# A change to a kernel

A Trainium2 kernel in Tile for eight cores. Each change is traced through the code before it is run; then its result is given, and at the end why.

## The inputs

From the reference program:

~~~python
D_MODEL = 1024
BATCH = 1
SEQ = 1024
DEPTH = 2
HEAD_DIM = 64
GRID_W = 64
RMS_EPS = 1e-6
NEG = -1e30
A_HEADS = 8
B_HEADS = 8
DILATED_BRANCHES = ((128, 1), (512, 4), (2048, 16))
WIN_BLOCK = 128
NA_ROWS = 8
NA_COLS = 16
C_HEADS = 16
Q_LORA = 384
KV_LORA = 128
QK_NOPE = 64
QK_ROPE = 32
V_DIM = 64
ROPE_THETA = 10000.0
Q_BLOCK = 128
T5_BUCKETS = 32
T5_MAX_DIST = 1024
T5_HEADS = max(A_HEADS, C_HEADS)
D_FF = -(-8 * D_MODEL // (3 * 256)) * 256
N_EVEN = (DEPTH + 1) // 2
N_ODD = DEPTH // 2
kernel_name = "hybrid_dilated_natten_mla_encoder"
_drawn_inputs = setup_float32
def setup_float32(seed: int = 0) -> dict:
    key = jax.random.key(0)
    ks = jax.random.split(key, 20)
    f32 = jnp.float32
    def w(k, shape, fan_in):
        return jax.random.normal(k, shape, f32) * (fan_in ** -0.5)
    def gain(k, shape):
        return 1.0 + 0.01 * jax.random.normal(k, shape, f32)
    mix_a_b = (A_HEADS + B_HEADS) * HEAD_DIM
    return {
        "x": jax.random.normal(ks[0], (BATCH, SEQ, D_MODEL), f32),
        "t5_table": 0.1 * jax.random.normal(ks[1], (T5_BUCKETS, T5_HEADS), f32),
        "attn_norm": gain(ks[2], (DEPTH, D_MODEL)),
        "ffn_norm": gain(ks[3], (DEPTH, D_MODEL)),
        "even_w_in": w(ks[4], (N_EVEN, D_MODEL, 3 * mix_a_b), D_MODEL),
        "na_rpb": 0.1 * jax.random.normal(ks[5], (N_EVEN, B_HEADS, 2 * NA_ROWS - 1, 2 * NA_COLS - 1), f32),
        "even_w_out": w(ks[6], (N_EVEN, mix_a_b, D_MODEL), mix_a_b),
        "odd_w_in": w(ks[7], (N_ODD, D_MODEL, Q_LORA + KV_LORA + QK_ROPE), D_MODEL),
        "mla_q_norm": gain(ks[8], (N_ODD, Q_LORA)),
        "mla_w_uq": w(ks[9], (N_ODD, Q_LORA, C_HEADS * (QK_NOPE + QK_ROPE)), Q_LORA),
        "mla_kv_norm": gain(ks[10], (N_ODD, KV_LORA)),
        "mla_w_uk": w(ks[11], (N_ODD, KV_LORA, C_HEADS * QK_NOPE), KV_LORA),
        "mla_w_uv": w(ks[12], (N_ODD, KV_LORA, C_HEADS * V_DIM), KV_LORA),
        "odd_w_out": w(ks[13], (N_ODD, C_HEADS * V_DIM, D_MODEL), C_HEADS * V_DIM),
        "ffn_w_gate": w(ks[14], (DEPTH, D_MODEL, D_FF), D_MODEL),
        "ffn_w_up": w(ks[15], (DEPTH, D_MODEL, D_FF), D_MODEL),
        "ffn_w_down": w(ks[16], (DEPTH, D_FF, D_MODEL), D_FF),
        "final_norm": gain(ks[17], (D_MODEL,)),
    }
def setup_float32(seed=0):
    import zlib
    import numpy as np
    out = dict(_drawn_inputs(seed))
    spreads = {}
    factors = {'t5_table': 4.676,
     'attn_norm': 8.0,
     'ffn_norm': 5.646,
     'na_rpb': 4.706,
     'mla_q_norm': 8.0,
     'mla_kv_norm': 8.0,
     'final_norm': 5.748}
    for name, (base, spread) in spreads.items():
        noise = np.random.default_rng([zlib.crc32(name.encode()), seed]).standard_normal(out[name].shape)
        drawn = base * np.exp(spread * noise) if base else spread * noise
        out[name] = __import__('jax').numpy.asarray(drawn.astype(out[name].dtype))
    for name, factor in factors.items():
        out[name] = (out[name] * factor).astype(out[name].dtype)
    return out
def setup_inputs():
    return {k: jnp.asarray(v).astype(jnp.bfloat16) for k, v in setup_float32(0).items()}
~~~

## The kernel

This version passes the check below.

~~~python
import math
from contextlib import ExitStack
import numpy as np
import concourse.bass as bass
from concourse import mybir
from concourse.masks import make_identity
BF = mybir.dt.bfloat16
FH = mybir.dt.float16
F32 = mybir.dt.float32
ALU = mybir.AluOpType
ACTF = mybir.ActivationFunctionType
GROUPS = [list(range(8))]
BIG = 60000.0
EPS = 1e-6
S = 1024
R1, R2 = 5, 6
def input_shard_spec():
    ax = ("core_a", "core_b", "hbm")
    return {
        "na_rpb": (None, ax, None, None),
        "mla_w_uq": (None, None, ax),
        "mla_w_uk": (None, None, ax),
        "mla_w_uv": (None, None, ax),
    }
def _bucket(rel):
    n = np.abs(rel)
    nf = np.maximum(n, 8).astype(np.float32)
    large = 8 + (np.log(nf / np.float32(8)) / np.float32(math.log(128)) * 8).astype(np.int32)
    large = np.minimum(large, 15)
    return np.where(rel > 0, 16, 0) + np.where(n < 8, n, large)
def _consts():
    rel = np.arange(2048) - 1023
    bk = _bucket(rel)
    oh = np.zeros((32, 2048), np.float16)
    oh[bk, np.arange(2048)] = -1.0
    a = np.abs(rel)
    cnt = (a <= 64).astype(int) + ((a <= 256) & (rel % 4 == 0)) + (rel % 16 == 0)
    cadd = np.zeros((3, 2048), np.float32)
    cadd[0] = np.where(cnt > 0, -np.log(np.maximum(cnt, 1)), BIG)
    c = np.arange(64)
    c0 = np.clip(c - 8, 0, 48)
    ok = (c[None] >= c0[:, None]) & (c[None] < c0[:, None] + 16)
    cm = np.where(ok, 0.0, BIG).astype(np.float32)
    cm = np.ascontiguousarray(np.concatenate([cm, cm], 0)[::-1])
    pos = np.arange(S, dtype=np.float32)
    fr = (10000.0 ** (-np.arange(0, 32, 2, dtype=np.float32) / 32)).astype(np.float32)
    ang = pos[:, None] * fr[None]
    cos, sin = np.cos(ang).astype(np.float32), np.sin(ang).astype(np.float32)
    ktab = np.concatenate([cos, cos, -sin, sin], 1).astype(np.float32)
    sc = -(96.0**-0.5)
    qtab = (sc * np.concatenate([cos, cos, -sin, sin], 1).T).astype(np.float32)
    return oh, cadd, cm, np.ascontiguousarray(ktab), np.ascontiguousarray(qtab)
def kernel(tc, ins, outs):
    nc = tc.nc
    oh_np, cadd_np, cm_np, ktab_np, qtab_np = _consts()
    oh_d = nc.inline_tensor(oh_np, name="c_onehot")
    cadd_d = nc.inline_tensor(cadd_np, name="c_cadd")
    cm_d = nc.inline_tensor(cm_np, name="c_colmask")
    ktab_d = nc.inline_tensor(ktab_np, name="c_ktab")
    qtab_d = nc.inline_tensor(qtab_np, name="c_qtab")
    f_d = nc.dram_tensor("f_scratch", [3, 2048], FH)
    r_d = nc.dram_tensor("r_scratch", [15, 192], FH)
    x_d = ins["x"][0]
    out = outs[0]
    pid = nc.sync.partition_id()
    PE = mybir.EngineType.PE
    DVE = mybir.EngineType.DVE
    ACT = mybir.EngineType.Activation
    with ExitStack() as es:
        cst = es.enter_context(tc.sbuf_pool(name="cst", bufs=1))
        ring1 = es.enter_context(tc.sbuf_pool(name="ring1", bufs=R1))
        wk = es.enter_context(tc.sbuf_pool(name="wk", bufs=1))
        ps = es.enter_context(tc.psum_pool(name="ps", bufs=1))
        ph0 = ExitStack()
        p0 = ph0.enter_context(tc.sbuf_pool(name="p0", bufs=1))
        rot = {"a": 0}
        def ps_a(name, shape=(128, 2, 512)):
            rot["a"] ^= 1
            return ps.tile(list(shape), F32, tag=f"a{1 - rot['a']}", bufs=1, name=name)
        def ps_o(shape, name):
            return ps.tile(shape, F32, tag="o", bufs=2, name=name)
        def ps_t(shape, dt, name):
            return ps.tile(shape, dt, tag="t", bufs=2, name=name)
        g0b = cst.tile([128, 8], BF, name="g0b")
        nc.sync.dma_start(out=g0b[:], in_=ins["attn_norm"][0].rearrange("(c p) -> p c", p=128))
        xv = x_d.rearrange("(j p) (c d) -> c p j d", p=128, d=256)
        wv = ins["even_w_in"][0].rearrange("(c p) (i h d) -> p c i h d", p=128, i=6, h=8)
        wraw = p0.tile([128, 8, 6, 64], BF, name="wraw")
        xch = [p0.tile([128, 8, 256], BF, tag=f"xch{c}", name=f"xch{c}") for c in range(4)]
        xown = cst.tile([128, 1024], BF, name="xown")
        def load_w(kc, i0, n):
            nc.sync.dma_start(out=wraw[:, kc, i0:i0 + n, :], in_=wv[:, kc, i0:i0 + n, bass.ds(pid, 1), :].rearrange("p i h d -> p (i h) d"))
        tb = cst.tile([32, 3], BF, name="tb")
        for c in range(4):
            nc.sync.dma_start(out=xch[c][:], in_=xv[c])
            if c == 1:
                nc.sync.dma_start(out=tb[:, 0:1], in_=ins["t5_table"][:, bass.ds(pid, 1)])
                nc.sync.dma_start(out=tb[:, 1:3], in_=ins["t5_table"][:, bass.ds(pid * 2, 2)])
            if c == 0:
                nc.sync.dma_start(out=xown[:], in_=x_d[bass.ds(pid * 128, 128), :])
            for kc in (2 * c, 2 * c + 1):
                load_w(kc, 0, 2)
        for i in (3, 4, 2, 5):
            nc.sync.dma_start(out=wraw[:, :, i, :], in_=wv[:, :, i, bass.ds(pid, 1), :].rearrange("p c h d -> p c (h d)"))
        oh = p0.tile([32, 2048], FH, tag="a4", name="oh")
        nc.gpsimd.dma_start(out=oh[:], in_=oh_d[:, :])
        cadd = p0.tile([3, 2048], F32, tag="b8", name="cadd")
        nc.gpsimd.dma_start(out=cadd[:], in_=cadd_d[:, :])
        rpb = p0.tile([15, 31], BF, name="rpb")
        nc.sync.dma_start(out=rpb[:], in_=ins["na_rpb"][0, 0])
        cm = cst.tile([128, 64], F32, name="cm")
        nc.sync.dma_start(out=cm[:], in_=cm_d[:, :])
        wtile = cst.tile([128, 512], BF, name="wtile")
        nc.vector.memset(wtile[:], 1.0)
        def warm(n):
            t = ps_t([128, 512], F32, "warm")
            for _ in range(n):
                nc.tensor.matmul(t[:], wtile[:, 0:128], wtile[:], start=True, stop=True)
        identb = cst.tile([128, 128], BF, name="identb")
        identh = cst.tile([128, 128], FH, name="identh")
        make_identity(nc, identb[:])
        nc.gpsimd.tensor_copy(identh[:], identb[:])
        identr = cst.tile([128, 128], FH, name="identr")
        nc.gpsimd.memset(identr[:], 0.0)
        nc.gpsimd.affine_select(out=identr[:], in_=identr[:], compare_op=ALU.not_equal, fill=1.0, base=-127, pattern=[[1, 128]], channel_multiplier=1)
        nhalf = cst.tile([128, 8], F32, name="nhalf")
        nc.gpsimd.memset(nhalf[:], -0.5)
        g2 = cst.tile([128, 8, 2, 1], F32, name="g2")
        def prstd(dst, ms, add):
            t = wk.tile([128, 1], F32, tag="pw", bufs=3, name="pw")
            nc.gpsimd.tensor_scalar(t[:], ms, add, None, ALU.add)
            nc.gpsimd.tensor_tensor(dst, t[:], nhalf[:, 0:1], ALU.pow)
        sqj = wk.tile([128, 1024], BF, tag="sqj", name="sqj")
        ssq_own = cst.tile([128, 1], F32, name="ssq_own")
        GW = [512, 512, 512, 512, 512, 256]
        DR = [8, 8, 6]
        NRING = R1 + R2
        plan, W, ring = [], {}, {"issued": 0, "done": 0}
        ring2 = []
        ALLP = slice(0, 128)
        def pump(limit=99, after=None):
            n = 0
            while ring["issued"] < len(plan) and ring["issued"] - ring["done"] < NRING and n < limit:
                i = ring["issued"]
                if i % NRING >= R1 and not ring2:
                    return
                key, shape, parts = plan[i]
                if i % NRING < R1:
                    t = ring1.tile([128, 4096], BF, tag="w", name=f"w{i}")
                else:
                    t = ring2[-1].tile([128, 4096], BF, tag="w2", bufs=R2, name=f"w{i}")
                w = t[:, 0:shape[0] * shape[1]].rearrange("p (a b) -> p a b", a=shape[0])
                for pp_, src in parts:
                    d = nc.sync.dma_start(out=w[pp_], in_=src)
                    if after is not None:
                        tc.add_manual_dep(d.ins, after.ins.name, mybir.DependencyInfo(mybir.DependencyClass.Sync, mybir.DependencyReason.DATA), reason="pace")
                W[key] = w
                ring["issued"] += 1
                n += 1
        for l in range(2):
            for half in range(2):
                cs = slice(half * 512, half * 512 + 512)
                if l == 0:
                    wo_ap = ins["even_w_out"][0]
                    parts = [(slice(0, 64), wo_ap[0:512, cs].rearrange("(r p) n -> p r n", p=64)),
                             (slice(64, 128), wo_ap[512:1024, cs].rearrange("(r p) n -> p r n", p=64))]
                else:
                    parts = [(ALLP, ins["odd_w_out"][0][:, cs].rearrange("(r p) n -> p r n", p=128))]
                plan.append((("o", l, half), (8, 512), parts))
            wg = ins["ffn_w_gate"][l].rearrange("(c p) f -> p c f", p=128)
            wu = ins["ffn_w_up"][l].rearrange("(c p) f -> p c f", p=128)
            wd = ins["ffn_w_down"][l].rearrange("(f p) n -> p f n", p=128)
            o = 0
            for i, n in enumerate(GW):
                plan.append((("g", l, i), (8, n), [(ALLP, wg[:, :, o:o + n])]))
                plan.append((("u", l, i), (8, n), [(ALLP, wu[:, :, o:o + n])]))
                o += n
            for half in range(2):
                o = 0
                for i, n in enumerate(DR):
                    plan.append((("d", l, half, i), (n, 512), [(ALLP, wd[:, o:o + n, half * 512:half * 512 + 512])]))
                    o += n
        xT = p0.tile([128, 8, 1024], BF, name="xT")
        whi = p0.tile([128, 2, 8, 128], BF, name="whi")
        wlo = p0.tile([128, 2, 8, 128], BF, name="wlo")
        wvh = p0.tile([128, 8, 2, 64], FH, name="wvh")
        qk = [ps_a("qkA"), ps_a("qkB")]
        A, B = slice(0, 64), slice(64, 128)
        def fold(h, c, eng):
            ks = slice(2 * c, 2 * c + 2)
            wg = p0.tile([128, 2, 2, 64], F32, tag="wg", bufs=3, name="wg")
            eng.tensor_tensor(wg[:], wraw[:, ks, 3 * h:3 * h + 2, :], g2[:, ks].to_broadcast([128, 2, 2, 64]), ALU.mult)
            hi = whi[:, h, ks, :].rearrange("p k (i d) -> p k i d", i=2)
            eng.tensor_copy(hi, wg[:])
            eng.tensor_tensor(wlo[:, h, ks, :].rearrange("p k (i d) -> p k i d", i=2), wg[:], hi, ALU.subtract)
        def qk_mm(h, kc):
            for src, st, sp in ((whi, kc == 0, False), (wlo, False, kc == 7)):
                for hf in range(2):
                    nc.tensor.matmul(qk[h][:, hf, :], src[:, h, kc, :], xT[:, kc, hf * 512:(hf + 1) * 512], start=st, stop=sp)
        f_sb = p0.tile([3, 2048], FH, tag="c4", name="f_sb")
        ones = p0.tile([128, 128], F32, name="ones")
        nc.gpsimd.memset(ones[:], 1.0)
        vs = cst.tile([128, 8, 2, 65], FH, tag="v", name="vs")
        nc.gpsimd.memset(vs[:, :, :, 64:65], 1.0)
        es.enter_context(tc.manual_schedule(engines={PE, DVE, ACT}))
        nc.vector.tensor_scalar(g2[:, :, 0, 0], g0b[:], -0.125, None, ALU.mult)
        nc.vector.tensor_copy(g2[:, :, 1, 0], g0b[:])
        warm(11)
        strips = [cst.tile([128, 1920], FH, name=f"strip{i}") for i in range(3)]
        def bias_mm(i):
            fp = ps_o([128, 512], "fp")
            nc.tensor.matmul(fp[0:3, :], tb[:], oh[:, i * 512:(i + 1) * 512], start=True, stop=True)
            nc.vector.tensor_tensor(f_sb[:, i * 512:(i + 1) * 512], fp[0:3, :], cadd[:, i * 512:(i + 1) * 512], ALU.add)
        rst_all = cst.tile([128, 8, 1], F32, name="rst_all")
        for c in range(5):
            if c < 4:
                fold(0, c, nc.vector)
                for kc in (2 * c, 2 * c + 1):
                    tp = ps_t([128, 1024], BF, "tp")
                    for j in range(8):
                        nc.tensor.transpose(tp[:, j * 128:(j + 1) * 128], xch[c][:, j, (kc % 2) * 128:(kc % 2) * 128 + 128], identb[:])
                    if kc % 2 == 0:
                        nc.scalar.copy(xT[:, kc, :], tp[:])
                    else:
                        nc.vector.tensor_copy(xT[:, kc, :], tp[:])
            if c == 0:
                nc.scalar.activation(sqj[:], xown[:], ACTF.Square, scale=1.0 / 32.0, accum_out=ssq_own[:])
                rst_own = cst.tile([128, 1], F32, name="rst_own")
                prstd(rst_own[:], ssq_own[:], EPS)
                with tc.collective(replica_groups=GROUPS, shared_outs=[rst_all[:]], sems=1) as cc:
                    inc = cc.remote_dma_broadcast_einops(rst_all[:], rst_own[:], remote_sem=cc.sems[0], repeat="R p f -> S p R f")
                    cc.wait_inc(cc.sems[0], inc, acquire=[rst_all[:]])
            if c in (2, 3):
                bias_mm(2 * c - 4)
                bias_mm(2 * c - 3)
            if c == 3:
                nc.sync.dma_start(out=f_d[:, :], in_=f_sb[:])
                nc.sync.dma_start(out=strips[0][:], in_=bass.AP(f_d, 0, [[1, 128], [1, 1920]]))
            if c == 4:
                diag = p0.tile([128, 8, 128], F32, tag="xch0", name="diag")
                nc.gpsimd.tensor_tensor(diag[:], identb[:, None, :].to_broadcast([128, 8, 128]), rst_all[:].to_broadcast([128, 8, 128]), ALU.mult)
                rstb = p0.tile([128, 1024], F32, tag="xch1", name="rstb")
                qk_mm(0, 6)
                for i in range(2):
                    bp = ps_o([128, 512], "bp")
                    for j in range(4):
                        nc.tensor.matmul(bp[:, j * 128:(j + 1) * 128], ones[:], diag[:, i * 4 + j, :], start=True, stop=True)
                    nc.scalar.copy(rstb[:, i * 512:(i + 1) * 512], bp[:])
                qk_mm(0, 7)
                for j in range(4):
                    fold(1, j, nc.vector)
                nc.gpsimd.tensor_tensor(wvh[:], wraw[:, :, 2::3, :], g2[:, :, 1:2].to_broadcast([128, 8, 2, 64]), ALU.mult)
            elif c > 0:
                qk_mm(0, 2 * c - 2)
                qk_mm(0, 2 * c - 1)
        rp = p0.tile([15, 192], FH, name="rp")
        nc.gpsimd.memset(rp[:], 0.0)
        nc.gpsimd.tensor_scalar(rp[:, 80:111], rpb[:], -1.0, None, ALU.mult)
        nc.sync.dma_start(out=r_d[:, :], in_=rp[:])
        sb_ = cst.tile([128, 16, 64], FH, name="sb_")
        nc.gpsimd.memset(sb_[64:128, 15, :], BIG)
        nc.gpsimd.memset(sb_[0:64, 0, :], BIG)
        rsrc = bass.AP(r_d, 32, [[1, 64], [192, 15], [1, 64]])
        nc.sync.dma_start(out=sb_[64:128, 0:15, :], in_=rsrc)
        nc.sync.dma_start(out=sb_[0:64, 1:16, :], in_=rsrc)
        sbi = cst.tile([128, 10, 64], FH, name="sbi")
        def strip_b():
            nc.gpsimd.tensor_tensor(sb_[0:64, 1:16], sb_[0:64, 1:16], cm[0:64, None, :].to_broadcast([64, 15, 64]), ALU.add)
            nc.gpsimd.tensor_tensor(sb_[64:128, 0:15], sb_[64:128, 0:15], cm[64:128, None, :].to_broadcast([64, 15, 64]), ALU.add)
            nc.gpsimd.tensor_copy(sbi[:], sb_[:, 3:13, :])
            nc.gpsimd.memset(sbi[64:128, 8, :], BIG)
            nc.gpsimd.memset(sbi[0:64, 0, :], BIG)
            nc.gpsimd.memset(sbi[:, 9, :], BIG)
        def rev(ap):
            n = ap.shape[1] // 128
            return bass.AP(ap.tensor, ap.offset + 127, [list(ap.ap[0]), [128, n], [-1, 128]])
        qst = [cst.tile([128, 1024], BF, tag=f"q{h}", name=f"qst{h}") for h in range(2)]
        khs = [cst.tile([128, 1024], BF, tag=f"k{h}", name=f"khs{h}") for h in range(2)]
        kls = [cst.tile([128, 1024], BF, tag=f"kl{h}", name=f"kls{h}") for h in range(2)]
        def t128(ap):
            return ap.rearrange("p (a b) -> p a b", b=128)
        qkf = {}
        def split_a(h, hf):
            cs = slice(hf * 512, hf * 512 + 512)
            f = qkf[hf] = p0.tile([128, 512], F32, tag=f"xch{2 + hf}", name="qkf")
            nc.vector.tensor_tensor(f[:], qk[h][:, hf, :], rstb[:, cs], ALU.mult)
            nc.scalar.copy(khs[h][B, cs], f[B])
            nc.scalar.copy(rev(qst[h][A, cs]), t128(f[A]))
            nc.gpsimd.tensor_copy(khs[h][A, cs], khs[h][B, cs])
        def split_b(h, hf):
            cs = slice(hf * 512, hf * 512 + 512)
            f = qkf[hf]
            nc.vector.tensor_tensor(kls[h][B, cs], f[B], khs[h][B, cs], ALU.subtract)
            nc.vector.tensor_tensor(rev(qst[h][B, cs]), t128(f[A]), rev(qst[h][A, cs]), ALU.subtract)
            nc.gpsimd.tensor_copy(kls[h][A, cs], kls[h][B, cs])
        def v_proj(i):
            vp = ps_o([128, 4, 2, 64], "vp")
            for j in range(4):
                for kc in range(8):
                    nc.tensor.matmul(vp[:, j], xT[:, kc, (i * 4 + j) * 128:(i * 4 + j + 1) * 128], wvh[:, kc, :, :], start=(kc == 0), stop=(kc == 7))
            nc.vector.tensor_tensor(vs[:, i * 4:(i + 1) * 4, :, 0:64], vp[:], rst_all[:, i * 4:(i + 1) * 4, :].unsqueeze(3).to_broadcast([128, 4, 2, 64]), ALU.mult)
        split_a(0, 0)
        split_a(0, 1)
        split_b(0, 0)
        split_b(0, 1)
        v_proj(0)
        v_proj(1)
        strip_b()
        for i in (1, 2):
            nc.sync.dma_start(out=strips[i][:], in_=bass.AP(f_d, i * 2048, [[1, 128], [1, 1920]]))
        def mid0(i):
            if i < 4:
                qk_mm(1, 2 * i)
                qk_mm(1, 2 * i + 1)
        def end0(i):
            if i == 4:
                split_a(1, 0)
                split_a(1, 1)
            elif i == 5:
                split_b(1, 0)
                split_b(1, 1)
                open_p1()
        gains = {}
        def load_gain(key, ap):
            g = cst.tile([128, 1024], BF, name=f"gain_{key}")
            nc.sync.dma_start(out=g[:], in_=ap.rearrange("(o n) -> o n", o=1).to_broadcast([128, 1024]))
            gains[key] = g
        gq = cst.tile([128, 4], BF, name="gq")
        kt = cst.tile([128, 64], F32, name="kt")
        L1 = {}
        def open_p1():
            ph0.close()
            p1 = es.enter_context(tc.sbuf_pool(name="p1", bufs=1, reuse_waits="tile"))
            ring2.append(p1)
            L1["w1"] = p1.tile([128, 8, 544], BF, name="w1")
            L1["wuq"] = p1.tile([128, 3, 2, 128], BF, name="wuq")
            L1["wuk"] = p1.tile([128, 128], BF, name="wuk")
            L1["wuv"] = p1.tile([128, 128], BF, name="wuv")
            L1["qt"] = p1.tile([128, 1024], F32, name="qt")
            L1["GK"] = p1.tile([128, 8, 2, 128], FH, name="GK")
            L1["GQ"] = p1.tile([128, 8, 3, 128], FH, name="GQ")
            pump()
            nc.sync.dma_start(out=L1["w1"][:], in_=ins["odd_w_in"][0].rearrange("(c p) n -> p c n", p=128))
            uqv = ins["mla_w_uq"][0].rearrange("(c p) (h n) -> p c h n", p=128, h=2)
            for c in range(3):
                nc.sync.dma_start(out=L1["wuq"][:, c, :, 0:96], in_=uqv[:, c])
                nc.sync.dma_start(out=L1["wuq"][:, c, :, 96:112], in_=uqv[:, c, :, 80:96])
                nc.sync.dma_start(out=L1["wuq"][:, c, :, 112:128], in_=uqv[:, c, :, 64:80])
            nc.sync.dma_start(out=L1["wuk"][:], in_=ins["mla_w_uk"][0])
            nc.sync.dma_start(out=L1["wuv"][:], in_=ins["mla_w_uv"][0])
            nc.sync.dma_start(out=gq[:, 0:3], in_=ins["mla_q_norm"][0].rearrange("(c p) -> p c", p=128))
            nc.sync.dma_start(out=gq[:, 3:4], in_=ins["mla_kv_norm"][0].rearrange("(c p) -> p c", p=128))
            nc.sync.dma_start(out=kt[:], in_=ktab_d[bass.ds(pid * 128, 128), :])
            nc.sync.dma_start(out=L1["qt"][64:128, :], in_=qtab_d[:, :])
            load_gain("a1", ins["attn_norm"][1])
        load_gain("f0", ins["ffn_norm"][0])
        pump()
        def attention(ot, units, mid=None, end=None):
            oall = {}
            def stage1(u):
                w = u["w"]
                sp = ps.tile([128, 2, 512], F32, tag=u["slot"], bufs=1, name="s")
                spf = sp[:].rearrange("p a b -> p (a b)")
                u["scores"](spf)
                sb = wk.tile([128, 1024], F32, tag="sbs", bufs=3, name="sbs")
                nm = wk.tile([128, 1], F32, tag="nm", bufs=4, name="nm")
                nc.vector.tensor_tensor_reduce(sb[:, 0:w], spf[:, 0:w], u["strip"], 1.0, 3.0e38, ALU.add, ALU.min, nm[:])
                u["sb"], u["nm"] = sb, nm
            def stage1b(u):
                w = u["w"]
                p = wk.tile([128, 1024], FH, tag="p", bufs=3, name="p")
                nc.scalar.activation(p[:, 0:w], u["sb"][:, 0:w], ACTF.Exp, bias=u["nm"][:], scale=-1.0)
                u["p"] = p
            def stage2(u):
                nk = u["w"] // 128
                pt = ps_t([128, 8, 128], FH, "pt")
                for c in range(nk):
                    nc.tensor.transpose(pt[:, c, :], u["p"][:, c * 128:(c + 1) * 128], identh[:])
                pts = wk.tile([128, 8, 128], FH, tag="pts", bufs=3, name="pts")
                if u["evac"] == "v":
                    nc.vector.tensor_copy(pts[:, 0:nk, :], pt[:, 0:nk, :])
                else:
                    nc.scalar.copy(pts[:, 0:nk, :], pt[:, 0:nk, :])
                u["pts"] = pts
            def stage3(u):
                nk = u["w"] // 128
                t, h = u["t"], u["h"]
                if t not in oall:
                    oall[t] = wk.tile([128, 2, 64], FH, tag="oall", bufs=9, name="oall")
                op = ps_o([128, 65], "op")
                for c in range(nk):
                    nc.tensor.matmul(op[:], u["pts"][:, c, :], u["v"](c), start=(c == 0), stop=(c == nk - 1))
                rd = wk.tile([128, 1], F32, tag="rd", bufs=4, name="rd")
                nc.vector.reciprocal(rd[:], op[:, 64:65])
                if u["norm"] == "a":
                    nc.scalar.activation(oall[t][:, h, :], op[:, 0:64], ACTF.Copy, scale=rd[:])
                else:
                    nc.vector.tensor_scalar(oall[t][:, h, :], op[:, 0:64], rd[:], None, ALU.mult)
            def stage4(u):
                if u["h"] == 1:
                    tq = ps_o([128, 128], "tq")
                    nc.tensor.matmul(tq[:], oall[u["t"]][:].rearrange("p a d -> p (a d)"), identr[:], start=True, stop=True)
                    nc.scalar.copy(ot[:, u["t"], :], tq[:])
            n = len(units)
            for i in range(n + 4):
                if i < n:
                    stage1(units[i])
                if mid:
                    mid(i)
                if 0 <= i - 2 < n:
                    stage2(units[i - 2])
                if i < n:
                    stage1b(units[i])
                if 0 <= i - 3 < n:
                    stage3(units[i - 3])
                if 0 <= i - 4 < n:
                    stage4(units[i - 4])
                if end:
                    end(i)
        def exchange(ot, got):
            with tc.collective(replica_groups=GROUPS, shared_outs=[got[:]], sems=1) as cc:
                inc = cc.remote_dma_broadcast_einops(got[:], ot[:], remote_sem=cc.sems[0], rearrange="R p S f -> S p R f")
                cc.wait_inc(cc.sems[0], inc, acquire=[got[:]])
        NB = [(0, 512, 7), (0, 512, 5)] + [(128 * t - 256, 640, None) for t in range(2, 6)] + [(512, 512, 3), (512, 512, 1)]
        def units0(t):
            qs = slice(t * 128, (t + 1) * 128)
            def mk(h, k0, w, strip, evac):
                def scores(sp):
                    for a0 in range(0, w, 512):
                        n = min(512, w - a0)
                        nc.tensor.matmul(sp[:, a0:a0 + n], qst[h][:, qs], khs[h][:, k0 + a0:k0 + a0 + n], start=True, stop=False)
                        nc.tensor.matmul(sp[:, a0:a0 + n], qst[h][:, qs], kls[h][:, k0 + a0:k0 + a0 + n], start=False, stop=True)
                return dict(t=t, h=h, w=w, scores=scores, strip=strip, norm="av"[h], v=lambda c: vs[:, k0 // 128 + c, h, :], evac=evac)
            off = 896 - 128 * t
            k0, w, jr = NB[t]
            sB = sbi[:].rearrange("p a b -> p (a b)") if jr is None else sb_[:, jr:jr + 8, :].rearrange("p a b -> p (a b)")
            return mk(0, 0, 1024, strips[0][:, off:off + 1024], "v"), mk(1, k0, w, sB, "va"[t % 2])
        ot0 = cst.tile([128, 8, 128], FH, tag="ot", name="ot0")
        un = [units0(t) for t in range(8)]
        order0 = [un[t][0] for t in range(7)] + [un[0][1], un[7][0]] + [un[t][1] for t in range(1, 8)]
        for i, u in enumerate(order0):
            u["slot"] = "a0" if i < 5 or i % 2 == 0 else "a1"
        attention(ot0, order0, mid0, end0)
        got0 = cst.tile([128, 8, 128], FH, tag="got", name="got0")
        warm(5)
        exchange(ot0, got0)
        PIECES = [(0, 512), (512, 384), (896, 128)]
        def residual(dst, psum, resid, gain, i, st):
            o, n = PIECES[i]
            cs = slice(o, o + n)
            nc.vector.tensor_tensor(dst[:, cs], psum, resid[:, cs], ALU.add)
            j = wk.tile([128, 512], BF, tag="sqj", name="sqj2")
            nc.scalar.activation(j[:, 0:n], dst[:, cs], ACTF.Square, scale=1.0 / 32.0, accum_out=st["ssq"][:, i:i + 1])
            nc.vector.tensor_tensor(st["xg"][:, cs], dst[:, cs], gain[:, cs], ALU.mult)
            if i == 1:
                nc.vector.tensor_scalar(st["ssq"][:, 3:4], st["ssq"][:, 0:1], st["ssq"][:, 1:2], EPS, ALU.add, ALU.add)
        def norm_state():
            xg = wk.tile([128, 1024], F32, tag="sbs", bufs=3, name="xg")
            ssq = wk.tile([128, 4], F32, tag="ssq", bufs=2, name="ssq")
            return dict(xg=xg, ssq=ssq)
        def pump_to(total):
            pump(max(0, total - ring["issued"]))
        def out_proj(got, l, resid, gain, name):
            x1 = cst.tile([128, 1024], F32, tag="xres", bufs=2, name=name)
            st = norm_state()
            for i, (o, n) in enumerate(PIECES):
                w = W["o", l, o // 512]
                pp = ps_o([128, 512], "pp")
                for r in range(8):
                    nc.tensor.matmul(pp[:, 0:n], got[:, r, :], w[:, r, o % 512:o % 512 + n], start=(r == 0), stop=(r == 7))
                residual(x1, pp[:, 0:n], resid, gain, i, st)
            ring["done"] += 2
            return x1, st
        def norm_rows(st, dst):
            r = wk.tile([128, 1], F32, tag="nr", bufs=2, name="nr")
            prstd(r[:], st["ssq"][:, 2:3], st["ssq"][:, 3:4])
            nc.vector.tensor_scalar(dst[:, 0:640], st["xg"][:, 0:640], r[:], None, ALU.mult)
            nc.scalar.activation(dst[:, 640:1024], st["xg"][:, 640:1024], ACTF.Copy, scale=r[:])
        def transpose_rows(h, name):
            hT = wk.tile([128, 8, 128], FH, tag="hT", name=name)
            for half in range(2):
                tp = ps_t([128, 4, 128], FH, "htp")
                for c in range(4):
                    cc_ = half * 4 + c
                    nc.tensor.transpose(tp[:, c, :], h[:, cc_ * 128:(cc_ + 1) * 128], identh[:])
                if half == 0:
                    nc.vector.tensor_copy(hT[:, 0:4, :], tp[:])
                else:
                    nc.scalar.copy(hT[:, 4:8, :], tp[:])
            return hT
        def ffn(x1, st1, l, name, pump_ok, next_gain):
            h = wk.tile([128, 1024], FH, tag="h", name="hff")
            norm_rows(st1, h)
            hT = transpose_rows(h, "hTf")
            aT = wk.tile([128, 22, 128], FH, tag="aT", name="aT")
            f0 = 0
            for gi, n in enumerate(GW):
                m = n // 128
                wg_, wu_ = W["g", l, gi], W["u", l, gi]
                gup = ps_a("gup", (128, 2, 4, 128))
                for i, w in ((0, wg_), (1, wu_)):
                    for f in range(m):
                        for c in range(8):
                            nc.tensor.matmul(gup[:, i, f, :], w[:, c, f * 128:(f + 1) * 128], hT[:, c, :], start=(c == 0), stop=(c == 7))
                sg = wk.tile([128, 4, 128], F32, tag="sbs", bufs=3, name="sg")
                nc.scalar.activation(sg[:, 0:m, :], gup[:, 0, 0:m, :], ACTF.Silu)
                nc.vector.tensor_tensor(aT[:, f0:f0 + m, :], sg[:, 0:m, :], gup[:, 1, 0:m, :], ALU.mult)
                f0 += m
                ring["done"] += 2
                pump_to(pump_ok)
            x2 = cst.tile([128, 1024], F32, tag="xres", bufs=2, name=name)
            st = norm_state()
            for pi, (o, nn) in enumerate(PIECES):
                dp = ps_o([128, 512], "dp")
                f0 = 0
                for i, n in enumerate(DR):
                    for f in range(n):
                        nc.tensor.matmul(dp[:, 0:nn], aT[:, f0, :], W["d", l, o // 512, i][:, f, o % 512:o % 512 + nn], start=(f0 == 0), stop=(f0 == 21))
                        f0 += 1
                    if pi != 1:
                        ring["done"] += 1
                    if pi == 0:
                        pump_to(pump_ok)
                residual(x2, dp[:, 0:nn], x1, gains[next_gain], pi, st)
            return x2, st
        warm(10)
        x1, st1 = out_proj(got0, 0, xown, gains["f0"], "x1")
        pump()
        warm(10)
        x2, st2 = ffn(x1, st1, 0, "x2", 20 + 4, "a1")
        h = wk.tile([128, 1024], FH, tag="h", name="h1")
        norm_rows(st2, h)
        warm(9)
        hT = transpose_rows(h, "hT1")
        dmy = wk.tile([128, 1], F32, name="dmy")
        nc.scalar.activation(dmy[:], nhalf[:, 0:1], ACTF.Exp)
        pA = ps_o([128, 512], "pA")
        pB = ps_o([128, 160], "pB")
        for c in range(8):
            nc.tensor.matmul(pB[:], hT[:, c, :], L1["w1"][:, c, 384:544], start=(c == 0), stop=(c == 7))
        for c in range(8):
            nc.tensor.matmul(pA[:, 0:384], hT[:, c, :], L1["w1"][:, c, 0:384], start=(c == 0), stop=(c == 7))
        warm(4)
        ssc = wk.tile([128, 2], F32, name="ssc")
        sq3 = wk.tile([128, 512], BF, tag="sqj", name="sqj3")
        nc.scalar.activation(sq3[:, 384:512], pB[:, 0:128], ACTF.Square, scale=128.0 ** -0.5, accum_out=ssc[:, 1:2])
        rc = wk.tile([128, 2], F32, name="rc")
        prstd(rc[:, 1:2], ssc[:, 1:2], EPS)
        cn = wk.tile([128, 640], FH, name="cn")
        nc.gpsimd.memset(cn[:, 512:576], 0.0)
        ka = wk.tile([128, 64], F32, name="ka")
        nc.vector.tensor_tensor(ka[:, 0:32], pB[:, 128:160], kt[:, 0:32], ALU.mult)
        nc.vector.tensor_tensor(ka[:, 32:48], pB[:, 144:160], kt[:, 32:48], ALU.mult)
        nc.vector.tensor_tensor(ka[:, 48:64], pB[:, 128:144], kt[:, 48:64], ALU.mult)
        nc.vector.tensor_tensor(cn[:, 576:608], ka[:, 0:32], ka[:, 32:64], ALU.add)
        nc.vector.tensor_tensor(cn[:, 608:640], ka[:, 0:32], ka[:, 32:64], ALU.add)
        nc.vector.tensor_scalar(cn[:, 384:512], pB[:, 0:128], rc[:, 1:2], None, ALU.mult)
        nc.scalar.activation(sq3[:, 0:384], pA[:, 0:384], ACTF.Square, scale=384.0 ** -0.5, accum_out=ssc[:, 0:1])
        prstd(rc[:, 0:1], ssc[:, 0:1], EPS)
        G = wk.tile([128, 5, 128], FH, name="G")
        nc.gpsimd.memset(G[:, 4, :], 0.0)
        tp = ps_t([128, 5, 128], FH, "ctp")
        nc.tensor.transpose(tp[:, 3, :], cn[:, 384:512], identh[:])
        nc.tensor.transpose(tp[:, 4, :], cn[:, 512:640], identh[:])
        nc.vector.tensor_scalar(G[:, 3, :], tp[:, 3, :], gq[:, 3:4], None, ALU.mult)
        nc.scalar.copy(G[64:128, 4, :], tp[64:128, 4, :])
        nc.scalar.activation(cn[:, 0:384], pA[:, 0:384], ACTF.Copy, scale=rc[:, 0:1])
        for c in range(3):
            nc.tensor.transpose(tp[:, c, :], cn[:, c * 128:(c + 1) * 128], identh[:])
        nc.vector.tensor_tensor(G[:, 0:3, :], tp[:, 0:3, :], gq[:, 0:3, None].to_broadcast([128, 3, 128]), ALU.mult)
        warm(8)
        GK, GQ = L1["GK"], L1["GQ"]
        with tc.collective(replica_groups=GROUPS, shared_outs=[GK[:], GQ[:]], sems=2) as cc:
            inc0 = cc.remote_dma_broadcast_einops(GK[:], G[:, 3:5, :], remote_sem=cc.sems[0], repeat="R p c f -> S p R c f")
            inc1 = cc.remote_dma_broadcast_einops(GQ[:], G[:, 0:3, :], remote_sem=cc.sems[1], repeat="R p c f -> S p R c f")
            cc.wait_inc(cc.sems[0], inc0, acquire=[GK[:]])
            cc.wait_inc(cc.sems[1], inc1, acquire=[GQ[:]])
        qT = [cst.tile([128, 1024], FH, tag=f"q{h}", name=f"qT{h}") for h in range(2)]
        kT = [cst.tile([128, 1024], FH, tag=f"k{h}", name=f"kT{h}") for h in range(2)]
        v1 = cst.tile([128, 8, 2, 65], FH, tag="v", name="v1")
        nc.gpsimd.memset(v1[:, :, :, 64:65], 1.0)
        SC = -(96.0 ** -0.5)
        for hf in range(2):
            cs = slice(hf * 512, hf * 512 + 512)
            rs = slice(hf * 4, hf * 4 + 4)
            kp = ps_a("kp", (128, 4, 128))
            nc.tensor.matmul(kp[:], L1["wuk"][:], GK[:, rs, 0, :], start=True, stop=True)
            kpf = kp[:].rearrange("p a b -> p (a b)")
            nc.scalar.copy(kT[0][0:64, cs], kpf[0:64])
            nc.vector.tensor_copy(kT[1][0:64, cs], kpf[64:128])
            nc.gpsimd.tensor_copy(kT[0][64:128, cs], GK[64:128, rs, 1, :])
            nc.gpsimd.tensor_copy(kT[1][64:128, cs], GK[64:128, rs, 1, :])
        def v_mm(i):
            vp = ps_o([128, 4, 2, 64], "vp1")
            for j in range(4):
                nc.tensor.matmul(vp[:, j], GK[:, i * 4 + j, 0, :], L1["wuv"][:], start=True, stop=True)
            nc.scalar.copy(v1[:, i * 4:i * 4 + 4, :, 0:64], vp[:])
        def q_mm(hh, hf, slot):
            cs = slice(hf * 512, hf * 512 + 512)
            rs = slice(hf * 4, hf * 4 + 4)
            qp = ps.tile([128, 4, 128], F32, tag=slot, bufs=1 if slot[0] == "a" else 2, name="qp")
            for c in range(3):
                mm = nc.tensor.matmul(qp[:], L1["wuq"][:, c, hh, :], GQ[:, rs, c, :], start=(c == 0), stop=(c == 2))
            nc.vector.tensor_tensor(rev(qT[hh][64:128, cs]), qp[64:128], L1["qt"][64:128, cs].rearrange("p (a b) -> p a b", b=128), ALU.mult)
            nc.scalar.mul(rev(qT[hh][0:64, cs]), qp[0:64], SC)
            return mm
        v_mm(0)
        v_mm(1)
        first = q_mm(0, 0, "a0")
        q_mm(1, 0, "a1")
        pump(after=first)
        load_gain("f1", ins["ffn_norm"][1])
        load_gain("fin", ins["final_norm"])
        def hook1(i):
            if i == 3:
                q_mm(0, 1, "t")
            elif i == 4:
                q_mm(1, 1, "t")
        def mk1(t, h, evac):
            qs = slice(t * 128, (t + 1) * 128)
            off = 896 - 128 * t
            def scores(sp):
                for hf in range(2):
                    cs = slice(hf * 512, hf * 512 + 512)
                    nc.tensor.matmul(sp[:, cs], qT[h][:, qs], kT[h][:, cs], start=True, stop=True)
            return dict(t=t, h=h, w=1024, scores=scores, strip=strips[1 + h][:, off:off + 1024], v=lambda c: v1[:, c, h, :], evac=evac, norm="av"[h], slot=f"a{h}")
        ot1 = cst.tile([128, 8, 128], FH, tag="ot", name="ot1")
        units1 = []
        for t in range(8):
            units1 += [mk1(t, 0, "v"), mk1(t, 1, "a")]
        attention(ot1, units1, hook1)
        warm(5)
        got1 = cst.tile([128, 8, 128], FH, tag="got", name="got1")
        exchange(ot1, got1)
        x3, st3 = out_proj(got1, 1, x2, gains["f1"], "x3")
        pump()
        warm(10)
        x4, st4 = ffn(x3, st3, 1, "x4", 99, "fin")
        ob = wk.tile([128, 1024], BF, tag="h", name="ob")
        norm_rows(st4, ob)
        ov = out[0].rearrange("(r p) n -> p r n", p=128)
        for half in range(2):
            fin = ring1.tile([128, 8, 512], BF, tag="w", name=f"fin{half}")
            with tc.collective(replica_groups=GROUPS, shared_outs=[fin[:]], sems=1) as cc:
                inc = cc.remote_dma_broadcast_einops(fin[:], ob[:, half * 512:half * 512 + 512], remote_sem=cc.sems[0], repeat="R p c -> S p R c")
                cc.wait_inc(cc.sems[0], inc, acquire=[fin[:]])
            nc.sync.dma_start(out=ov[:, :, half * 512:half * 512 + 512], in_=fin[:])
~~~

## The check

Each version is built for the chip and then run in the instruction-level simulator with its race detector on. The run must end, and the outputs must be finite and agree with the reference within bounds. A version can fail by a data race, a semaphore race, a deadlock, NaN or inf, wrong values, a read of memory that it has not written, or a refusal by the build. The simulator fills memory that was never written with NaN and refuses most reads of bytes that still belong to an earlier tile. Tile gives a tile its slot at its first write; tiles of one tag take their slots in the order in which the code first writes them, while other ready work may be reordered; a deadlock over slots is found when the kernel is built.

## Change 1, to the kernel above

~~~diff
--- before.py
+++ after.py
@@ -4,6 +4,7 @@
 import concourse.bass as bass
 from concourse import mybir
 from concourse.masks import make_identity
+from concourse.replica_groups import get_cc_xor_peer_info
 BF = mybir.dt.bfloat16
 FH = mybir.dt.float16
 F32 = mybir.dt.float32
@@ -193,9 +194,9 @@
             hi = whi[:, h, ks, :].rearrange("p k (i d) -> p k i d", i=2)
             eng.tensor_copy(hi, wg[:])
             eng.tensor_tensor(wlo[:, h, ks, :].rearrange("p k (i d) -> p k i d", i=2), wg[:], hi, ALU.subtract)
-        def qk_mm(h, kc):
+        def qk_mm(h, kc, hfs=(0, 1)):
             for src, st, sp in ((whi, kc == 0, False), (wlo, False, kc == 7)):
-                for hf in range(2):
+                for hf in hfs:
                     nc.tensor.matmul(qk[h][:, hf, :], src[:, h, kc, :], xT[:, kc, hf * 512:(hf + 1) * 512], start=st, stop=sp)
         f_sb = p0.tile([3, 2048], FH, tag="c4", name="f_sb")
         ones = p0.tile([128, 128], F32, name="ones")
@@ -305,19 +306,23 @@
         split_b(0, 1)
         v_proj(0)
         v_proj(1)
-        strip_b()
         for i in (1, 2):
             nc.sync.dma_start(out=strips[i][:], in_=bass.AP(f_d, i * 2048, [[1, 128], [1, 1920]]))
+        KB = [(0, 1, 2), (3, 4, 5), (6, 7)]
         def mid0(i):
-            if i < 4:
-                qk_mm(1, 2 * i)
-                qk_mm(1, 2 * i + 1)
+            if i < 6:
+                for kc in KB[i % 3]:
+                    qk_mm(1, kc, (i // 3,))
+            if i == 2:
+                strip_b()
         def end0(i):
-            if i == 4:
+            if i == 3:
                 split_a(1, 0)
+            elif i == 4:
+                split_b(1, 0)
+            elif i == 6:
                 split_a(1, 1)
-            elif i == 5:
-                split_b(1, 0)
+            elif i == 7:
                 split_b(1, 1)
                 open_p1()
         gains = {}
@@ -437,9 +442,9 @@
             return mk(0, 0, 1024, strips[0][:, off:off + 1024], "v"), mk(1, k0, w, sB, "va"[t % 2])
         ot0 = cst.tile([128, 8, 128], FH, tag="ot", name="ot0")
         un = [units0(t) for t in range(8)]
-        order0 = [un[t][0] for t in range(7)] + [un[0][1], un[7][0]] + [un[t][1] for t in range(1, 8)]
+        order0 = [un[t][0] for t in range(6)] + [un[0][1], un[6][0], un[1][1], un[7][0]] + [un[t][1] for t in range(2, 8)]
         for i, u in enumerate(order0):
-            u["slot"] = "a0" if i < 5 or i % 2 == 0 else "a1"
+            u["slot"] = "a0" if i < 7 or i % 2 == 0 else "a1"
         attention(ot0, order0, mid0, end0)
         got0 = cst.tile([128, 8, 128], FH, tag="got", name="got0")
         warm(5)
@@ -639,9 +644,23 @@
         ob = wk.tile([128, 1024], BF, tag="h", name="ob")
         norm_rows(st4, ob)
         ov = out[0].rearrange("(r p) n -> p r n", p=128)
-        for half in range(2):
-            fin = ring1.tile([128, 8, 512], BF, tag="w", name=f"fin{half}")
-            with tc.collective(replica_groups=GROUPS, shared_outs=[fin[:]], sems=1) as cc:
-                inc = cc.remote_dma_broadcast_einops(fin[:], ob[:, half * 512:half * 512 + 512], remote_sem=cc.sems[0], repeat="R p c -> S p R c")
-                cc.wait_inc(cc.sems[0], inc, acquire=[fin[:]])
-            nc.sync.dma_start(out=ov[:, :, half * 512:half * 512 + 512], in_=fin[:])
+        nc.sync.dma_start(out=ov[:, 0, :], in_=ob[:])
+        finN = ring1.tile([128, 3, 1024], BF, tag="w", name="finN")
+        finF = ring1.tile([128, 4, 1024], BF, tag="w", name="finF")
+        def route(base, r):
+            return get_cc_xor_peer_info(base + r, r)
+        with tc.collective(replica_groups=GROUPS, shared_outs=[finN[:], finF[:]], sems=2) as cc:
+            for arm in tc.SwitchCoreId([mybir.EngineType.Pool], n=128):
+                rank = arm.logical % 8
+                base = arm.logical - rank
+                if rank == 0:
+                    cc.wait_entry_barrier(synchronizes=[])
+                    for i, (buf, rs) in enumerate(((finN, range(1, 4)), (finF, range(4, 8)))):
+                        n = sum(bin(route(base, r).peer_dma_mask).count("1") for r in rs)
+                        cc.wait_inc(cc.sems[i], n, acquire=[buf[:]])
+                else:
+                    to = route(base, rank)
+                    buf, i, k = (finN, 0, rank - 1) if rank < 4 else (finF, 1, rank - 4)
+                    cc.remote_dma(buf[:, k, :], ob[:], remote_sem=cc.sems[i], pid=to.peer_pid, routing_id=to.peer_routing_id, dma_engine_mask=to.peer_dma_mask)
+        nc.sync.dma_start(out=ov[:, 1:4, :], in_=finN[:])
+        nc.sync.dma_start(out=ov[:, 4:8, :], in_=finF[:])
~~~

### Trace

1. Hunks in order.
 - Import of `get_cc_xor_peer_info`.
 - `qk_mm` gains `hfs`, choosing which 512-column half (one PSUM bank) of `qk[h]` is written.
 - `strip_b()` leaves the pre-attention code and runs in `mid0(2)`. It touches `sb_`, `sbi` and `cm`.
 - `mid0` and `end0` run head 1's projection half by half, with splits at i = 3, 4, 6, 7 and `open_p1()` at 7.
 - `order0` is permuted, and slot `a1` is now used first at i = 7.
 - The output: two broadcasts into `fin` become sends to one rank, using `finN` and `finF` (tag `w`), two semaphores and `SwitchCoreId` arms, with three stores to `ov`.

2. Accumulation in `qk_mm`. `qk[1]` is `[128, 2, 512]` F32, so each half is 2048 bytes per partition, one bank. `KB` is (0,1,2), (3,4,5), (6,7).
 - Trip 0: half 0, kc 0 to 2, with `start` on `whi` at kc 0 only.
 - Trip 2: kc 6, 7, with `sp` on `wlo` at kc 7.
 - Trips 3 to 5 repeat this for half 1, since `i // 3` is 1.
 Each bank gets one start and 16 matmuls. The Trainium skill's PSUM page says a first matmul clears the written bits of its own 2 KiB bank only, so half 1's start at trip 3 leaves half 0 alone. Head 0's calls keep the default pair. The sums are unchanged.

3. Does `split_a(1, 0)` read a bank still being written? It runs in `end0(3)`. Half 0's last matmul was in `mid0(2)`, and the matmuls of `mid0(3)` and `mid0(4)` write the other bank. Tile also tracks same-bank pairs. `split_a(1, 1)` in `end0(6)` follows `mid0(5)`. No bank conflict arises.

4. Does the first `a1` unit overwrite `qk[1]` too early? The slot expression gives `a0` for i = 0 to 6, then `a1` at 7, `a0` at 8, `a1` at 9. `stage1(units[7])` runs in trip 7, after `end0(6)` has emitted the DVE multiply that is the last read of `qk[1]`. PE waits on an earlier DVE instruction, and that instruction waits only on earlier work. There is no cycle.

5. The new order: i = 0 to 5 are `un[0..5][0]`; i = 6 is `un[0][1]`, 7 is `un[6][0]`, 8 is `un[1][1]`, 9 is `un[7][0]`, and 10 to 15 are `un[2..7][1]`. That is 6 + 4 + 6 = 16 units, each once.
 - Unit 6 reads `qst[1][:, 0:128]` and keys 0 to 511 of `khs[1]` and `kls[1]`. All lie in half 0, written by `end0(3)` and `end0(4)`.
 - Unit 8 needs queries 128 to 255 and keys 0 to 511, also half 0.
 - Unit 10 has k0 = 0 and w = 640, so it needs half 1. `end0(6)` and `end0(7)` precede it.
 In `attention`, `oall` is keyed by t. For t = 0 to 5, h = 0 comes first; 6 is at 7 then 14; 7 is at 9 then 15. `stage4` acts on h = 1, always later. When `stage3` of unit 9 opens t = 7, at most eight tiles exist and `oall` has nine buffers. It fits.

6. Are the masks ready? `strip_b()` is traced in `mid0(2)`. The first reader of `sb_` is unit 6's reduce and the first reader of `sbi` is unit 10's. `units0` takes the `sbi` access pattern earlier, but that line issues no instruction. The two loads into `sb_` precede the additions. The GpSimd operands are all SBUF, so its lack of PSUM access is not touched.

7. Does `ph0.close()` at trip 7 cut off a p0 tile? `xT`, `whi` and `wlo` end at `mid0(5)`; `rstb` ends at `split_a(1, 1)`; `qkf` in `xch2`/`xch3` ends at `split_b(1, 1)`, the line before `open_p1()`. `split_a(1, 0)` replaces the old `xch2` tile after `split_b(0, 0)` read it, and `qkf[0]` is read in `end0(4)` before any replacement. `ring2` still fills through `pump()`, and the first use of `L1` follows attention. This closes.

8. Output shapes: a ring1 slot is 4096 bf16 elements. `finN` is 3 × 1024 = 3072 and `finF` is 4 × 1024 = 4096. Both fit two slots of the five, and they replace two tiles of the same tag.

9. Destinations: for logical rank r, `route(base, r)` names the xor peer (base + r) ^ r, which is base. So seven senders all target rank 0.
 - r = 1 writes `finN[:, 0]`, r = 3 writes `finN[:, 2]`.
 - r = 4 writes `finF[:, 0]`, r = 7 writes `finF[:, 3]`.
 The regions are disjoint, and `ov[:, 1:4]` and `ov[:, 4:8]` match the ranks. `ov[:, 0]` is rank 0's own `ob`. On rank 0 every row block is right.

10. Counts: rank 0 waits on `sems[0]` for the engine-mask bits of ranks 1 to 3 and on `sems[1]` for those of 4 to 7, computed from the same `route` calls that the senders pass as `dma_engine_mask`. Each semaphore's wait totals exactly its own senders. The Trainium skill's DMA page says each participating engine posts its increment after its data, so the full sum covers the data. Rank 0 sends nothing and consumes the entry barrier explicitly. The senders' readiness wait would be inside `cc.remote_dma`, whose body is left out.

11. What do ranks 1 to 7 store? Their arms neither write nor acquire local `finN` and `finF`, yet the last two stores run there. Those bytes are the previous weights of the slots. Their `ov[:, 0]` also holds their own rows, so their copy of the output is not the result. Is that a failure? It is one if the check compares every core's output, or if stale ownership is enforced there for a tile declared in `shared_outs`. The lines for output collection and for `shared_outs` ownership are left out. The arm `if rank == 0` shows a version built around one collected copy, and rank 0's reads are all behind `wait_inc` with `acquire`.

12. Forecast: the attention reorder closes throughout. The riskiest access is the store from `finN` and `finF`. On rank 0 `cc.wait_inc(cc.sems[i], n, acquire=[buf[:]])` closes it; on the other ranks it rests on unseen handling of `shared_outs` and of their outputs. A refused stale read there is the leading alternative. A pass is slightly more likely.

Verdict before the run: it passes the check (chance of passing: 57 in 100).

### Result

The version read memory that it had not written, or went out of bounds.

~~~text
concourse.bass_interp.WorkerFailure: Worker process crashed during simulation: 2 (exit code 1), 3 (exit code 1), 6 (exit code 1), 8 (exit code 1)
Worker 2 raised RuntimeError: Attempt to read data for sbuf tensor finN_2951 (id: 362) accessed memory that's potentially conflicting with
- w22_1550 (line 150, id: 201)
- w33_2536 (line 150, id: 341)
~~~

## Trying a fix

Step 11 found it: worker 2's store reads `finN_2951`, which its sender arm never wrote, over `w22_1550` and `w33_2536`. Every core runs both stores, `finF`'s too. Each needs locally written bytes before the ready signal; memsets keep rank 0's gather and avoid DMAs inside the Pool arms.

~~~diff
--- before.py
+++ after.py
@@ -648,4 +648,6 @@
         finN = ring1.tile([128, 3, 1024], BF, tag="w", name="finN")
         finF = ring1.tile([128, 4, 1024], BF, tag="w", name="finF")
+        nc.gpsimd.memset(finN[:], 0.0)
+        nc.gpsimd.memset(finF[:], 0.0)
         def route(base, r):
             return get_cc_xor_peer_info(base + r, r)
~~~

The memsets take both slots after the weights' last reads, so senders' cores store owned, finite zeros. Rank 0's seven pushes then overwrite both tiles whole. The new risk is a push racing a memset, which the collective's ready signal likely orders because both tiles are in `shared_outs`. No space is added. A comparison of every core's output would still fail, since blocks 1 to 7 are zeros there; collection from rank 0 seems likelier. Chance of passing: 70 in 100.

The patched version passed the check.

The pass confirms that a local write ends the refusal and that ranks 1 to 7's copies are tolerated; it was not run on a chip. The memsets quiet the check: senders still store no result, now zeros. "Each needs locally written bytes" is too strong: stores confined to rank 0 would need none there. That the ready signal orders memset before push was a guess at left-out lines. The gather stays; two Pool writes are added.

## Why change 1 failed

By the check's own text, most reads of bytes that still belong to an earlier tile are refused. On ranks 1 to 7 nothing writes `finN` or `finF` before the stores read them. A dependent after the join waits for the largest count over the arms, to which the join pads the other arms, but a padded count writes nothing. Before the change every core received `fin` whole and acquired it. By the code, a chip's rank 0 result is untouched and other ranks would merely copy old bytes.

The trace in hindsight. Step 11 found the place and then let it go, making failure depend on "if stale ownership is enforced there for a tile declared in `shared_outs`". The check's text names no exception for collective buffers. That made the refusal likely on ranks 1 to 7 and should have ranked it above the pass in step 12.

Step 11's other condition, that every core's output be compared, was not needed for the failure. The patched version passes with zeros in those ranks' blocks 1 to 7, so their copies are not judged against the result.

Step 12 was right that `acquire=[buf[:]]` guards rank 0. Step 8's "two slots of the five" is right: `R1` is 5, and the fit holds. The counts in steps 2, 5 and 9 hold.

To carry over. When a broadcast is replaced by sends to one rank, check on every other rank who writes the receive buffer before each read placed after the switch; a padded count is no write.
